# A change to a kernel

A Trainium2 kernel in raw Bass. Each change is traced through the code before it is run; then its result is given, and at the end why.

## The inputs

From the reference program:

~~~python
D_MODEL = 1024
BATCH = 1
SEQ = 512
DEPTH = 1
GRID_W = 64
CTX_LEN = 256
MIX_WIDTH = D_MODEL // 2
HEAD_DIM = 64
GQA_HEADS = MIX_WIDTH // HEAD_DIM
GQA_KV_HEADS = GQA_HEADS // 4
NA_HEADS = MIX_WIDTH // HEAD_DIM
NA_WIN_ROWS = 8
NA_WIN_COLS = 16
FOURIER_WIDTH = MIX_WIDTH
FOURIER_GROUPS = 4
FOURIER_GROUP_DIM = FOURIER_WIDTH // FOURIER_GROUPS
CONV_WIDTH = MIX_WIDTH
CONV_KERNEL = 31
N_BRANCHES = 4
N_EXPERTS = 16
N_EXPERT_GROUPS = 4
EXPERTS_PER_GROUP = N_EXPERTS // N_EXPERT_GROUPS
TOP_K = 2
EXPERT_FF = D_MODEL // 2
Q_BLOCK = 128
ROPE_THETA = 10000.0
EPS = 1e-6
ATTN_SCALE = HEAD_DIM ** -0.5
GQA_Q_WIDTH = GQA_HEADS * HEAD_DIM
GQA_KV_WIDTH = GQA_KV_HEADS * HEAD_DIM
NA_WIDTH = NA_HEADS * HEAD_DIM
PROJ_SIZES = (GQA_Q_WIDTH, GQA_KV_WIDTH, GQA_KV_WIDTH, NA_WIDTH, NA_WIDTH, NA_WIDTH,
              FOURIER_WIDTH, 2 * CONV_WIDTH, N_BRANCHES * D_MODEL)
PROJ_SPLITS = tuple(int(v) for v in np.cumsum(PROJ_SIZES)[:-1])
DEPTH_2 = 2
RET_HEADS = 4
def setup_inputs(seed=0):
    out = dict(first_inputs(seed))
    for name, value in second_inputs(seed + 1).items():
        if name != "x":
            out[name + "_2"] = value
    return out
def setup_inputs(seed=0):
    import zlib
    import numpy as np
    out = dict(_drawn_inputs(seed))
    spreads = {}
    factors = {'norm1_g': 3.274,
     'q_norm_g': 8.0,
     'k_norm_g': 8.0,
     'na_rpb': 8.0,
     'conv_b': 3.572,
     'conv_norm_g': 5.69,
     'attn_norm_w_2': 2.677,
     'ret_norm_w_2': 6.888,
     'dsa_kv_norm_w_2': 8.0,
     'final_norm_w_2': 2.669}
    for name, (base, spread) in spreads.items():
        noise = np.random.default_rng([zlib.crc32(name.encode()), seed]).standard_normal(out[name].shape)
        drawn = base * np.exp(spread * noise) if base else spread * noise
        out[name] = jnp.asarray(drawn.astype(out[name].dtype))
    for name, factor in factors.items():
        out[name] = (out[name] * factor).astype(out[name].dtype)
    return out
~~~

## The kernel

This version passes the check below. Parts that the changes do not touch are left out, as marked.

~~~python
from contextlib import ExitStack
import concourse.bass as bass
from concourse import mybir
import numpy as np
F32 = mybir.dt.float32
F32R = mybir.dt.float32r
I32 = mybir.dt.int32
ALU = mybir.AluOpType
ACT = mybir.ActivationFunctionType
AX = mybir.AxisListType
P = 128
D = 1024
S = 512
C = 256
HD = 64
NK = D // P
NT = S // P
NC = C // P
UN = 512
UK = UN // P
# ... lines 21 to 27 left out
NEXP = 16
FF = 4096
NHEADS = 16
KEYS = S + C
# ... lines 32 to 48 left out
    def at(self, name, k=1):
        v = self.n.get(name, 0) + k
        for i, adds in self.frames:
            if adds.get(name, 0):
                v = i * adds[name] + v
        return v
    def next(self, name, k=1):
        v = self.at(name, k)
        self.skip(name, k)
        return v
    def skip(self, name, k=1):
        self.n[name] = self.n.get(name, 0) + k
# ... lines 61 to 63 left out
        before = dict(self.n)
# ... lines 65 to 92 left out
def program(nc, t, out, turns, only_first=False):
    ctx = ExitStack()
    with ctx:
        def sb(name, shape, dt=F32):
            return ctx.enter_context(nc.sbuf_tensor(name, shape, dt))
        def flat(ap):
            return ap.rearrange("p a b -> p (a b)")
        sems = Sems(nc, ctx)
        X = sb("X", [P, NT, D])
# ... lines 102 to 107 left out
        ST = [sb(f"ST{i}", [P, UK, S]) for i in range(2)]
        G = sb("G", [P, NK, S])
        Z = sb("Z", [P, 4, S + 2 * PADT])
        F = sb("F", [P, 2, 512])
        AT = sb("AT", [P, 3 * KEYS])
# ... lines 113 to 116 left out
        VT = sb("VT", [P, V_ALL])
        MODP = sb("MODP", [P, 52, 2])
        MOD = MODP[:, 4:52, :]
        CF = sb("CF", [P, 2, NK, 2])
# ... lines 121 to 123 left out
        IDN = sb("IDN", [P, P])
# ... lines 125 to 131 left out
        SM = sb("SM", [P, 4, 32])
        MXA, MXB, NM, DEN, RD = (sb(n, [P, 2]) for n in ("MXA", "MXB", "NM", "DEN", "RD"))
# ... lines 134 to 137 left out
        BKP = ctx.enter_context(nc.psum_tensor("BKP", [P, 2048], F32))
        BK = [BKP[:, i * 512:(i + 1) * 512] for i in range(4)]
        SC = ctx.enter_context(nc.psum_tensor("SCP", [P, 1024], F32))
        TP = ctx.enter_context(nc.psum_tensor("TPP", [P, 1024], F32))
        FOU = [SC[:, :], BKP[:, 0:1024]]
        OB = [BK[0][:, 0:HD], BK[1][:, 0:HD]]
        OT = [BK[0][s * HD:(s + 1) * HD, :] for s in range(2)]
        SCS = [SC[:, :], BKP[:, 1024:2048]]
# ... lines 146 to 157 left out
        CTX = [flat(ST[i][:])[:, 0:D] for i in range(2)]
# ... lines 159 to 162 left out
        STB = [ST[0][:], ST[1][:], XN[:, :, 256:768]]
        RPR = G[:, 4:8, :]
        OBR = [TP[:, 0:HD], TP[:, 512:512 + HD]]
        PR = [AT[:, b * KEYS:(b + 1) * KEYS] for b in range(2)]
        SB = [AT[:, 2 * KEYS:3 * KEYS], flat(W[1][:, 2:4, :])[:, 0:KEYS]]
        PTB_1 = [(W[0][:], W[1][:, 0:2, :]), (BV[:, 0:4, :], BV[:, 4:6, :])]
        PT2 = [W[0][:], XN[:, :, 256:768]]
# ... lines 170 to 175 stand in the diff
        WOH = [[aH[:], aL[:], aH[:], WH[l][:]] for l in range(2)]
        WOL = [[WL[l][:], WL[1 - l][:], WL[l][:], aL[:]] for l in range(2)]
        TB = [TP[:, 0:512], TP[:, 512:1024], SC[:, 0:512], SC[:, 512:1024]]
        YF = F[:, 0, :]
        QX = [flat(WH[s][:])[:, 0:S] for s in range(2)]
        KX = [flat(WH[s][:])[:, S:S + KEYS] for s in range(2)]
        KL = [flat(WH[s][:])[:, S + KEYS:S + 2 * KEYS] for s in range(2)]
        MW = [W[0][:], W[1][:], G[:, 4:8, :], AT[:, 0:UK * UN].rearrange("p (k n) -> p k n", k=UK),
              BV[:, 0:4, :], BV[:, 4:8, :]]
        SQUARED = [flat(ST[0][:])[:, D:2 * D], flat(ST[1][:])[:, D:2 * D], SC[:, :], BKP[:, D:2 * D]]
# ... lines 186 to 201 left out
        CVM, CVR, CVW = AT[:, 0:512], AT[:, 512:1024], AT[:, 1152:1664]
# ... lines 203 to 211 left out
        CU, CT = G[:, 0:4, :], G[:, 4:8, :]
# ... lines 213 to 220 left out
        IX = [SEL[:, tt, 0:(tt + 1) * P] for tt in range(NT)]
# ... lines 222 to 237 left out
        YT = [XN[:, 2 + b, :] for b in range(2)]
# ... lines 239 to 256 left out
        def _(sp):
# ... lines 258 to 358 left out
            def gate_unit(u, col):
                load(gblk(GWS[u]), t["w_in"][0][:, bass.ds(col, 256)].rearrange("(k p) c -> p k c", p=P), f"side_landed{u}")
# ... lines 361 to 364 left out
            def heads(count, base, nk, bias=None, before=None, gates=None, first=True, next_bias=None):
# ... lines 366 to 369 left out
                def values(h, s):
                    load(VS[s][:, 0:nk // P, :], pick(v_d, h)[0:nk, :].rearrange("(t p) d -> p t d", p=P), f"head_landed{s}")
                if first:
                    for s in range(2):
                        if before:
                            before(s)
                        qk(base + s, s)
                    for s in range(2):
# ... lines 378 to 384 stand in the diff
                    for s in range(2):
                        sp.wait_ge(sems["head_lo"], T.next("head_lo"))
# ... lines 387 to 390 left out
                    for s in range(2):
                        if bias is None:
                            T.skip("head_nm", NT)
                        else:
# ... lines 395 to 401 stand in the diff
                if gates is not None and base == 0:
                    for u in range(2):
                        next_gates(u, gates + 2048 + 256 * u)
# ... lines 405 to 411 stand in the diff
                        sp.wait_ge(sems["head_lo"], T.next("head_lo"))
                        sp.sem_inc(sems["paused"], 1)
                        qk(base + count + s, s)
# ... lines 415 to 421 stand in the diff
                if h < 2:
                    for b in range(2):
# ... lines 424 to 439 left out
            def mixed_heads(wo):
# ... lines 441 to 444 left out
                def values(h, s):
                    load(VS[s][:, 0:NT, :], pick(v_d, h)[0:S, :].rearrange("(t p) d -> p t d", p=P), f"head_landed{s}")
# ... lines 447 to 458 left out
                def later(i):
# ... lines 460 to 465 left out
                    for s in range(2):
                        sp.wait_ge(sems["head_o"], T.next("head_o"))
# ... lines 468 to 478 left out
                sp.wait_ge(sems["head_o"], T.next("head_o", 2))
# ... lines 480 to 486 left out
            def na_bias(h, s):
# ... lines 488 to 522 left out
            def experts_weights():
                first = T.at("w_lo", 1)
                T.skip("w_lo", NUNIT)
                expert = {}
                for m, (n, p) in enumerate(UNITS):
                    own = n if p < 4 else n - 1
                    sp.wait_ge(sems["w_lo"], first + m - (0 if m < 2 else 2))
# ... lines 530 to 553 left out
            def layer(l):
# ... lines 555 to 563 left out
                load(KNW, t["dsa_kv_norm_w_2"][bass.ds(l, 1), :].to_broadcast([P, P]), "lay_landed")
                load(RNW[:], t["ret_norm_w_2"].rearrange("l h d -> l (h d)")[bass.ds(l, 1), :].to_broadcast([P, 256]), "lay_landed")
# ... lines 566 to 577 left out
                def chunk(c):
                    blk(pick(t["w_up_2"], l), c * UN)
                    for hf in range(2):
                        unit(t["w_down_2"][bass.ds(l, 1), bass.ds(c * UN, UN), hf * UN:(hf + 1) * UN]
# ... lines 582 to 588 stand in the diff
                load(GF, row(t["final_norm_w_2"], D), "gf_landed")
            for i in range(NT):
                sp.wait_ge(sems["out_ready"], T.next("out_ready"))
# ... lines 592 to 594 left out
        def _(pool):
# ... lines 596 to 630 left out
            for jb in range(4 * NK):
                pool.wait_ge(sems["gt_ev"], jb + 2)
# ... lines 633 to 676 left out
        def _(pe):
# ... lines 678 to 707 left out
            def down(paired=False):
# ... lines 709 to 711 left out
                def part(j, ks):
                    for k in ks:
# ... lines 714 to 718 left out
                        mm = pe.matmul(BK[j], aL[:, k, cols], WH[s][:, k, :], start=False, stop=k == UK - 1,
                                       skip_group_check=True)
# ... lines 721 to 749 left out
            def normed_blk(form="F", n=UN):
                def turned(k):
                    for i in range(NT):
                        mm = pe.transpose(TB[k % 4][:, i * P:(i + 1) * P], XN[:, i, k * P:(k + 1) * P], IDN[:])
                    mm.then_inc(sems["norm_tr"], 1)
# ... lines 755 to 800 left out
            def x_turned(k0):
                def go(j):
                    k = k0 + j
                    if k >= 2:
                        pe.wait_ge(sems["norm_free"], T.next("norm_free"))
                    for i in range(NT):
                        c0 = (k % 2) * 512 + i * P
                        mm = pe.transpose(TP[:, c0:c0 + P], XN[:, i, k * P:(k + 1) * P], IDN[:])
                    mm.then_inc(sems["norm_tr"], 1)
# ... lines 810 to 828 left out
            def late_sums(first):
                for i in range(first, first + 4):
                    pe.wait_ge(sems["mod_lo"], 2 * NMOD + 2 * (i + 1))
                    for j in range(4):
                        c = 512 + (i * 4 + j) * 4
                        mm = pe.matmul(TP[:, c:c + 4], LSUM[i][:, j * P:(j + 1) * P], ONES, start=True, stop=True,
                                       skip_group_check=True)
# ... lines 836 to 865 left out
            def gates(n):
                u, j, half = n // 4, n % 4 // 2, n % 2
# ... lines 868 to 870 left out
                if half == 0:
                    pe.wait_ge(sems["gt_ev"], T.next("gt_ev"))
                for k in range(half * UK, half * UK + UK):
                    for a, (wp, ap) in enumerate(((wh, hH), (wl, hH), (wh, hL))):
                        mm = pe.matmul(BK[1][:, :], wp[:, k, j * P:(j + 1) * P], ap[:, k, :], start=k == 0 and a == 0,
                                       stop=k == NK - 1 and a == 2, skip_group_check=True)
                if half == 1:
                    mm.then_inc(sems["side_mm"], 1)
            def attend(count, loads, keys, PTB, read, beside=None):
                chunks = lambda n: range(0, keys(n % NT), 512)
                def scores(n):
# ... lines 882 to 884 left out
                    nk = keys(tt)
                    for c0 in range(0, nk, 512):
                        c1 = min(nk, c0 + 512)
                        dst = SCS[n % 2][:, c0:c1]
                        pe.matmul(dst, QX[s][:, tt * P:(tt + 1) * P], KX[s][:, c0:c1], start=True, stop=False,
                                  skip_group_check=True)
                        mm = pe.matmul(dst, QX[s][:, tt * P:(tt + 1) * P], KL[s][:, c0:c1], start=False, stop=True,
# ... lines 892 to 914 stand in the diff
                        if n + 2 < 2 * NT or not last:
                            pe.wait_ge(sems[read], T.next(read))
                            scores(n + 2)
                        else:
                            T.skip(read)
                        if beside:
# ... lines 921 to 927 stand in the diff
                T.skip("head_ptc:full", 2)
                scores(0)
                scores(1)
                body(True, False)
                pe.sem_inc(sems["paused"], 1)
                if count > 4:
                    T.loop(count // 2 - 2, lambda i: body(False, False))
# ... lines 935 to 945 stand in the diff
                    s, tt = (n // NT) % 2, n % NT
                    if tt == 0:
                        pe.wait_ge(sems["head_lo"], T.next("head_lo"))
                    dst, qx = SC2[n % 2][:, 0:(tt + 1) * P], QX[s ^ l][:, tt * P:(tt + 1) * P]
                    pe.matmul(dst, qx, KX[s ^ l][:, 0:(tt + 1) * P], start=True, stop=False, skip_group_check=True)
                    pe.matmul(dst, qx, KL[s ^ l][:, 0:(tt + 1) * P], start=False, stop=True,
                              skip_group_check=True).then_inc(sems["head_s"], 1)
                def turned(n):
                    pe.wait_ge(sems["head_exp"], T.next("head_exp"))
                    pe.wait_ge(sems["head_ptc"], T.next("head_ptc:free"))
                    for kt in range(n % NT + 1):
                        c0 = n % 2 * 512 + kt * P
                        mm = pe.transpose(TP[:, c0:c0 + P], PR[n % 2][:, kt * P:(kt + 1) * P], IDN[:])
                    mm.then_inc(sems["head_pt"], 1)
                def values(s, free=True):
                    pe.wait_ge(sems["head_ptc"], T.next("head_ptc:full", NT))
                    if s == 0 and free:
                        pe.wait_ge(sems["head_y"], T.next("head_y"))
                    pe.wait_ge(sems[f"head_landed{s}"], T.next(f"head_landed{s}", 16))
                    rows = slice(s * HD, (s + 1) * HD)
                    for kt in range(NT):
                        mm = pe.matmul(OT2[rows, kt * P:S], VS[s][:, kt, :], PT2[s][:, kt, kt * P:S], start=kt == 0,
                                  stop=kt == NT - 1, skip_group_check=True)
                    if s == 1:
                        pe.wait_ge(sems["head_rd"], T.next("head_rd", 2))
                        for tt in range(NT):
                            mm = pe.matmul(RD2[:, tt * P:(tt + 1) * P], RDW[tt // 2][:, tt % 2, :, :].rearrange("p s c -> p (s c)"), IDN[:],
                                           start=True, stop=True, skip_group_check=True)
                    mm.then_inc(sems["head_o"], 1)
# ... lines 975 to 1005 left out
                def body(i):
                    first, last = i == 0, i == 5
                    for n in range(2 * NT):
                        if n + 2 < 2 * NT or not last:
                            pe.wait_ge(sems["head_nm"], T.next("head_nm"))
# ... lines 1011 to 1019 left out
                pe.sem_inc(sems["head_o"], 2)
# ... lines 1021 to 1038 left out
                pe.wait_ge(sems["head_y"], T.next("head_y"))
# ... lines 1040 to 1058 left out
            def rows_of(src, bank):
                for k in range(NK):
                    mm = pe.matmul(bank[:, k * P:(k + 1) * P], src[:, k * P:(k + 1) * P], IDN[:], start=True, stop=True,
                                   skip_group_check=True)
# ... lines 1063 to 1100 left out
            pe.matmul(TP[:, 64:128], M_ONE, RT(5).rearrange("p t e -> p (t e)"), start=True, stop=True,
                      skip_group_check=True).then_inc(sems["rt_pe"], 1)
# ... lines 1103 to 1176 left out
                    def go(j):
                        index()
                        if j == 3 and IXTURNS[u] == 5:
                            index()
# ... lines 1181 to 1264 left out
        def _(act):
# ... lines 1266 to 1289 left out
            def copies(dst, cols=UN, nj=4, ready=None, each=None):
                def go():
                    for j in range(nj):
                        out(j, nj)
                        if each:
                            each(j)
                        act.activation(dst(j), BK[j][:, 0:cols], ACT.Copy).then_inc(sems[BANKS[j]], 1)
                    for j in range(nj, 4):
                        act.sem_inc(sems[BANKS[j]], 1)
                    if ready:
                        act.wait_ge(sems[BANKS[nj - 1]], T.at(BANKS[nj - 1]))
                        act.sem_inc(sems[ready], 1)
# ... lines 1302 to 1328 left out
            def half_square(i, hf, ready):
                act.wait_ge(sems[ready], T.next(ready))
                cols = slice(hf * UN, (hf + 1) * UN)
                act.activation(XN[:, i, cols], X[:, i, cols], ACT.Square, scale=1.0 / 32,
                               accum_out=SM[:, hf, i:i + 1]).then_inc(sems["norm_ss"], 1)
            def tile_square(i, ready):
                act.wait_ge(sems[ready], T.next(ready))
                for hf in range(2):
                    cols = slice(hf * UN, (hf + 1) * UN)
                    act.activation(XN[:, i, cols], X[:, i, cols], ACT.Square, scale=1.0 / 32,
                                   accum_out=SM[:, hf, i:i + 1]).then_inc(sems["norm_ss"], 1)
            def squares(name, src, nt, ready=None):
                for i in range(nt):
                    if ready:
                        act.wait_ge(sems[ready], T.next(ready))
                    act.activation((CTN if nt == NC else XN)[:, i, :], src(i), ACT.Square, accum_out=SM[:, 0, i:i + 1]).then_inc(
# ... lines 1345 to 1348 left out
            def norms_in(i):
                if i == 0:
                    act.wait_ge(sems["ctx_landed"], T.next("ctx_landed", 16 * NC))
                    for j in range(NC):
                        act.activation(CTN[:, j, :], CTX[j], ACT.Square, accum_out=SM[:, 0, j:j + 1]).then_inc(
                            sems["norm_ss"], 1)
                if i == 2:
                    act.wait_ge(sems["norm_rd"], T.next("norm_rd"))
                    act.wait_ge(sems["x_landed"], T.next("x_landed", 16 * NT))
                    for j in range(NT):
                        act.activation(SQUARED[j], X[:, j, :], ACT.Square,
                                       accum_out=SM[:, 0, j:j + 1]).then_inc(sems["norm_ss"], 1)
# ... lines 1361 to 1372 left out
            for i in range(NMOD):
                norms_in(i)
                for m in (2 * i + 2, 2 * i + 3):
                    if m < 2 * NMOD:
                        mod_hi(m)
                    if m % 2 == 0:
                        act.wait_ge(sems["mod_used"], 2 * i + 2)
                        act.activation(F[0:4, 0, :], BK[0][0:4, :], ACT.Copy).then_inc(sems["bank_free0"], 1)
# ... lines 1381 to 1421 left out
            for g in range(4):
                act.wait_ge(sems["fo_b"], T.next("fo_b"))
                act.activation(ST[0][:, g, :], TP[:, 0:512], ACT.Copy).then_inc(sems["fo_o"], 1)
            act.wait_ge(sems["fo_o"], T.next("fo_o", 4))
            act.sem_inc(sems["st_filled0"], 1)
            def conv_gate():
                for j in range(4):
                    out(j)
                    act.activation(CT[:, j, :], BK[j], ACT.Sigmoid).then_inc(sems[BANKS[j]], 1)
# ... lines 1431 to 1437 left out
            def gates(n, first, more):
                if more or n < 4:
                    gate_hi(1 - n // 4, n % 4)
                if n % 2:
                    b = n // 2 % 2
                    act.wait_ge(sems["side_mm"], T.next("side_mm"))
                    if not first or n >= 4:
                        act.wait_ge(sems[f"gt_stored{b}"], T.next(f"gt_stored{b}", 16))
                    act.activation(F[:, b, :], BK[1], ACT.Copy).then_inc(sems["gt_ev"], 1)
            def attend(count, keys, biased, PTB, beside=None, final=False):
                def rounded(s):
                    act.wait_ge(sems[f"qk_landed{s}"], T.next(f"qk_landed{s}", 64))
                    act.activation(QX[s], QS[s][:], ACT.Copy, scale=1.0 if biased else SCALE)
                    act.activation(KX[s][:, 0:keys(NT - 1)], KS[s][:, 0:keys(NT - 1)], ACT.Copy).then_inc(sems["head_hi"], 1)
                def exponential(n):
                    nk = keys(n % NT)
                    act.wait_ge(sems["head_nm"], T.next("head_nm"))
# ... lines 1455 to 1461 stand in the diff
                        if n + 1 < 2 * NT or not last:
                            exponential((n + 1) % (2 * NT))
                        if tt == 1 and not (last and s == 1):
                            rounded(1 - s)
                        if beside:
                            beside(n, first, not (last and final))
                        if tt == 0:
                            act.wait_ge(sems["head_o"], T.next("head_o:free"))
                        for c, c0 in enumerate(range(0, keys(tt), 512)):
                            c1 = min(c0 + 512, keys(tt))
                            bank = (n if keys(tt) <= 512 else c) % 2 * 512
# ... lines 1473 to 1490 left out
            def mixed_attention(l):
                def exponential(n):
                    nk = (n % NT + 1) * P
                    act.wait_ge(sems["head_nm"], T.next("head_nm"))
                    act.activation(PR[n % 2][:, 0:nk], SB[n % 2][:, 0:nk], ACT.Exp, bias=NM[:, n % 2:n % 2 + 1], scale=-1.0,
                                   accum_out=DENS[:, n // NT, n % NT:n % NT + 1]).then_inc(sems["head_exp"], 1)
                def output(i):
                    act.wait_ge(sems["head_y"], T.next("head_y"))
                    act.activation(hH[:, bass.ds(i + 2, 1), :].rearrange("p a q -> p (a q)"), YF, ACT.Copy).then_inc(
# ... lines 1500 to 1514 left out
                def body(i, first, last):
                    for n in range(2 * NT):
# ... lines 1517 to 1521 left out
                        if tt == 0:
                            act.wait_ge(sems["head_o"], T.next("head_o:free"))
                        act.wait_ge(sems["head_pt"], T.next("head_pt"))
                        if first and n == NT:
# ... lines 1526 to 1529 left out
                        if n == 2 and not first:
# ... lines 1531 to 1538 left out
                T.skip("head_o:free", 2)
            act.sem_inc(sems["gt_ev"], 1)
            for u in range(2):
                T.skip(f"side_landed{u}", 16 * NLATE)
            for q in range(4):
# ... lines 1544 to 1549 stand in the diff
                    T.skip(b)
            def y_hi(i):
                if i == 2:
# ... lines 1553 to 1577 left out
            def spread(name):
                act.wait_ge(sems[name + "_pe"], T.next(name + "_pe"))
                act.activation(GB, SC[:], ACT.Copy).then_inc(sems[name + "_gb"], 1)
# ... lines 1581 to 1586 left out
            act.activation(A2B, SC[:], ACT.Copy).then_inc(sems["bc_gb"], 1)
# ... lines 1588 to 1595 left out
            act.activation(G2B, SC[:], ACT.Copy).then_inc(sems["bc_gb"], 1)
            split("norm", NK, hH[:])
            act.wait_ge(sems["rt_pe"], T.next("rt_pe"))
            act.activation(LG, SC[0:2 * NEXP, 0:S], ACT.Copy).then_inc(sems["rt_act"], 1)
# ... lines 1600 to 1602 left out
            def experts():
                done = T.at("gemm_done:out", 0)
                T.skip("gemm_done:out", 4 * NUNIT)
                free = T.at("gemm_done:w", 0)
                T.skip("gemm_done:w", 4 * (NUNIT - 1))
                def hi_of(m):
                    at = [s0, 1 - s0, 2, 3][m % 4]
                    act.wait_ge(sems[f"w_landed{at}"], T.next(f"w_landed{at}", 16))
                    if m == 1:
                        act.wait_ge(sems["gemm_done"], free + 4)
# ... lines 1613 to 1615 left out
                def x_hi(n, half):
                    act.wait_ge(sems["x_tr"], 2 * n + half + 1)
# ... lines 1618 to 1620 left out
                def y_out(n):
# ... lines 1622 to 1624 left out
                    for hf in range(2):
                        ins = act.activation(YT[n % 2][:, hf * 512:(hf + 1) * 512], SC[:, hf * 512:(hf + 1) * 512], ACT.Copy)
                    ins.then_inc(sems["y_evac"], 1)
# ... lines 1628 to 1630 left out
                for n, p in STEPS:
# ... lines 1632 to 1641 left out
                    if p == 4 and n < NTILE:
                        act.wait_ge(sems["gemm_done"], done + 4 * (UNIT_AT[n, 3] + 1))
                        act.activation(SIG, BK[2 * (n % 2)], ACT.Sigmoid).then_inc(sems["s_sig"], 1)
# ... lines 1645 to 1653 left out
            for i in range(NT):
                act.wait_ge(sems["x3"], T.next("x3"))
                act.activation(Y2[:, i, :], X[:, i, :], ACT.Square, scale=1.0 / 32, accum_out=SM[:, 0, i:i + 1]).then_inc(
# ... lines 1657 to 1661 left out
                act.activation(Y2[:, i, :], XN[:, i, :], ACT.Square, scale=1.0 / 32, accum_out=SM[:, 1, i:i + 1]).then_inc(
# ... lines 1663 to 1667 left out
            def layer(l):
# ... lines 1669 to 1678 left out
                def indexed(u):
                    def go(j):
                        relu()
                        if j == 3 and IXTURNS[u] == 5:
                            relu()
# ... lines 1684 to 1709 left out
                def relus(u):
                    def go():
                        for j in range(4):
                            indexed(u)(j)
# ... lines 1714 to 1798 left out
        def _(v):
# ... lines 1800 to 1804 left out
            def link(ins):
                ins.then_inc(sems[link_sem], 1)
                v.wait_ge(sems[link_sem], T.next(link_sem))
# ... lines 1808 to 1914 left out
            for m in range(2):
                ins = v.tensor_copy(CF[:, 1, :, m], TP[:, V_C + 8 * m:V_C + 8 * m + 8])
# ... lines 1917 to 1949 left out
            for r, m in ((0, 0), (1, 1)):
                ins = v.scalar_tensor_tensor(AF[:, r, :], MOD[:, 8:16, m], 1.0, VT[:, V_N1:V_N2], ALU.add, ALU.mult)
# ... lines 1952 to 2034 left out
            def conv_in():
                for j in range(4):
                    out(j)
                    v.tensor_tensor(Z[:, j, PADT:PADT + S], BK[j], CT[:, j, :], ALU.mult).then_inc(sems[BANKS[j]], 1)
                v.wait_ge(sems[BANKS[3]], T.at(BANKS[3]))
# ... lines 2040 to 2046 stand in the diff
                    v.scalar_tensor_tensor(QX[s][HD:P, :], QS[s][HD:P, :], 1.0 if bias is not None else SCALE,
                                           QX[s][HD:P, :].bitcast(F32), ALU.mult, ALU.subtract)
                    v.tensor_tensor(KL[s][:, 0:nk], KS[s][:, 0:nk], KX[s][:, 0:nk].bitcast(F32),
                                    ALU.subtract).then_inc(sems["head_lo"], 1)
                def top(n, bias):
                    nk = keys(n % NT)
                    if n % NT == 0 and load_incs:
                        v.wait_ge(sems[f"bias_landed{n // NT}"], T.next(f"bias_landed{n // NT}", load_incs))
                    v.wait_ge(sems["head_s"], T.next("head_s"))
                    c = n % 2
                    if bias is None:
                        ins = v.tensor_reduce(NM[:, c:c + 1], SCS[c][:, 0:nk], AX.X, ALU.max, negate=True)
                    else:
# ... lines 2060 to 2092 stand in the diff
                if other is None:
                    body(0, True, False, bias, bias)
                else:
                    body(0, True, False, bias, bias)
                    body(1, False, False, bias, other)
                    bias = other
                done = 1 if other is None else 2
# ... lines 2100 to 2113 stand in the diff
                c = slice(q * 512, (q + 1) * 512)
                v.wait_ge(sems["side_hi"], T.next("side_hi"))
                v.tensor_tensor(GWL[u][:, c], GWS[u][:, c], GWH[u][:, c].bitcast(F32), ALU.subtract).then_inc(sems["side_lo"], 1)
            def conv_taps(j0):
                def go(i, n):
                    if n < 4 or j0 == 0 or not (isinstance(i, int) and i == 3):
                        gate_lo(1 - n // 4, n % 4)
                    if isinstance(i, int) and i * 2 * NT + n == NTAP:
                        return
                    at = n if isinstance(i, int) and i == 0 else i * (2 * NT) + n
                    for j in (j0, j0 + 1):
                        x, w = Z[:, j, bass.ds(at, S)], CW[:, j, bass.ds(at, 1)]
                        if isinstance(i, int) and i == 0 and n == 0:
                            ins = v.tensor_scalar(CU[:, j, :], x, w, None, ALU.mult)
                        else:
                            ins = v.scalar_tensor_tensor(CU[:, j, :], x, w, CU[:, j, :], ALU.mult, ALU.add)
                    link(ins)
# ... lines 2131 to 2137 stand in the diff
                v.tensor_tensor(KL[s ^ l][:, 0:S], KS[s][:, 0:S], KX[s ^ l][:, 0:S].bitcast(F32),
                                ALU.subtract).then_inc(sems["head_lo"], 1)
            def mixed_attention(l, chosen, dilated, beside):
                def top(n, bias):
# ... lines 2142 to 2145 left out
                    v.tensor_tensor_reduce(SB[c][:, 0:nk], SC2[c][:, 0:nk], bias(tt), -SCALE, -TAKEN, ALU.add, ALU.min,
                                           NM[:, c:c + 1]).then_inc(sems["head_nm"], 1)
                def inverse(s):
                    v.wait_ge(sems["head_exp"], T.at("head_exp"))
                    link(v.reciprocal(RDS[:, s, :], DENS[:, s, :]))
                    for half in range(2):
                        ins = v.tensor_copy(RDW[half][:, :, s, :],
                                            RDS[:, s, 2 * half:2 * half + 2].unsqueeze(2).to_broadcast([P, 2, HD]))
                    ins.then_inc(sems["head_rd"], 1)
                def put(i):
                    v.wait_ge(sems["head_o"], T.next("head_o"))
                    link(v.tensor_copy(YF, RD2))
                    v.tensor_tensor(YF, OT2, YF, ALU.mult).then_inc(sems["head_y"], 1)
# ... lines 2159 to 2183 left out
                def body(i, first, last, bias, bias_next):
                    for n in range(2 * NT):
                        s, tt = n // NT, n % NT
                        if not (first and n == 0):
                            v.wait_ge(sems["head_exp"], T.next("head_exp"))
                        if n + 1 < 2 * NT or not last:
                            top((n + 1) % (2 * NT), bias if n + 1 < 2 * NT else bias_next)
                        if n == 0 and not first:
                            v.wait_ge(sems["head_o"], T.next("head_o"))
# ... lines 2193 to 2211 left out
                v.wait_ge(sems["head_exp"], T.next("head_exp"))
                v.wait_ge(sems["head_o"], T.next("head_o"))
# ... lines 2214 to 2232 left out
            def na_bias(s, tt, sc, sb, least):
                if tt == 0:
                    link(v.scalar_tensor_tensor(ES[s][:], ES[s][:], 1 / SCALE,
                                                MSK[:].unsqueeze(1).to_broadcast([P, 14, 64]), ALU.mult, ALU.add))
                    v.sem_inc(sems["paused"], 1)
                j0 = 2 * (NT - 1 - tt)
                c = tt % 2
                add_min(sb[:, 0:S], sc[:, 0:S], flat(ES[s][:, j0:j0 + 8, :]), MXA[:, c:c + 1])
# ... lines 2241 to 2247 stand in the diff
            def y_lo(i):
                v.wait_ge(sems["yb_hi"], T.next("yb_hi"))
                v.tensor_tensor(YL[i], YS[i], YH[i].bitcast(F32), ALU.subtract).then_inc(sems["yb_used"], 1)
            def conv_square():
                for j in range(4):
                    ins = v.tensor_scalar(CU[:, j, :], CU[:, j, :], VT[:, V_CB + j:V_CB + j + 1], None, ALU.add)
                link(ins)
                v.tensor_tensor(CT, CU, CU, ALU.mult).then_inc(sems["cv_step"], 1)
            def conv_norm():
                v.wait_ge(sems["cv_pe"], T.next("cv_pe"))
                link(v.tensor_scalar(CVM, SC[:, 0:512], 1.0 / 512, EPS, ALU.mult, ALU.add))
                v.sem_inc(sems["cv_step"], 1)
                rsqrt(CVR, CVM, CVW)
            def conv_scale():
                for j in range(4):
                    ins = v.scalar_tensor_tensor(CU[:, j, :], CU[:, j, :], VT[:, V_CG + j:V_CG + j + 1], CVR,
                                                 ALU.mult, ALU.mult)
                link(ins)
# ... lines 2266 to 2270 left out
            def gated(i, hb):
                def go():
                    v.wait_ge(sems["act_ready"], 2 * i + hb + 1)
                    for j in range(4):
                        dst = BV[:, hb * 4 + j, :] if i == 0 else F[:, j % 2, :]
                        out(j)
                        v.tensor_tensor(dst, BK[j], GTS[hb][:, j, :], ALU.mult).then_inc(sems[BANKS[j]], 1)
                        if i:
                            v.wait_ge(sems[BANKS[j]], T.at(BANKS[j]))
                            link(v.tensor_tensor(BV[:, hb * 4 + j, :], BV[:, hb * 4 + j, :], F[:, j % 2, :], ALU.add))
                    v.wait_ge(sems[BANKS[3]], T.at(BANKS[3]))
                    v.sem_inc(sems["side_used"], 1)
# ... lines 2283 to 2309 left out
            for dst, src in ((flat(ST[0][:])[:, D:2 * D], AF[:, 2, :]), (flat(ST[1][:])[:, 0:D], MOD[:, 24:24 + NK, 0]),
                             (flat(ST[1][:])[:, D:2 * D], MOD[:, 40:40 + NK, 0])):
                ins = v.tensor_copy(dst.rearrange("p (k c) -> p k c", k=NK), src.unsqueeze(2).to_broadcast([P, NK, P]))
# ... lines 2313 to 2316 left out
            def add_x(hb, gain, ready=None):
                def go():
                    for j in range(4):
                        if ready and j:
                            v.sem_inc(sems[ready], 1)
                        xs = X[:, j, hb * UN:(hb + 1) * UN]
                        out(j)
                        if gain:
                            v.tensor_tensor(F[:, j % 2, :], BK[j], GB[:, hb * UN:(hb + 1) * UN], ALU.mult).then_inc(
                                sems[BANKS[j]], 1)
                            v.wait_ge(sems[BANKS[j]], T.at(BANKS[j]))
                            link(v.tensor_tensor(xs, xs, F[:, j % 2, :], ALU.add))
                        else:
                            v.tensor_tensor(xs, xs, BK[j], ALU.add).then_inc(sems[BANKS[j]], 1)
                            if ready:
                                v.wait_ge(sems[BANKS[j]], T.at(BANKS[j]))
                    if ready:
                        v.sem_inc(sems[ready], 1)
                return go
            def add_out(hb):
                def go():
                    for j in range(4):
                        xs = X[:, j, hb * UN:(hb + 1) * UN]
                        out(j)
                        v.tensor_tensor(F[:, j % 2, :], BK[j], GB[:, hb * UN:(hb + 1) * UN], ALU.mult).then_inc(
                            sems[BANKS[j]], 1)
                        v.wait_ge(sems[BANKS[j]], T.at(BANKS[j]))
                        link(v.tensor_tensor(xs, xs, F[:, j % 2, :], ALU.add))
                        v.sem_inc(sems["x2"], 1)
                        if hb and j:
                            tile_norm(j - 1, 5 if j == 1 else 1)
                    if hb:
                        tile_norm(3, 1)
# ... lines 2350 to 2383 left out
            for e in range(NEXP):
                ins = v.memset(SM[:, 3, e:e + 1], float(NEXP - e))
# ... lines 2386 to 2467 left out
                def go():
                    for j in range(4):
                        out(j)
                        if j >= 2:
                            v.wait_ge(sems["hid_lo"], T.next("hid_lo"))
                        make(F[:, j % 2, :], j).then_inc(sems[BANKS[j]], 1)
                        if j:
                            rest(j - 1)
                    rest(3)
                    v.wait_ge(sems["hid_lo"], T.next("hid_lo", 2))
# ... lines 2478 to 2679 left out
                    def go():
                        for j in range(NT):
                            out(j)
                            xs = X[:, j, hf * UN:(hf + 1) * UN]
                            v.tensor_tensor(xs, xs, BK[j], ALU.add).then_inc(sems[BANKS[j]], 1)
                            v.wait_ge(sems[BANKS[j]], T.at(BANKS[j]))
                            v.sem_inc(sems["x4"], 1)
                            if hf == 1 and l == 0:
                                tile_norm(j, 5 if j == 0 else 1)
                            if hf == 1 and l == 1:
                                y = root(j, "norm", 5 if j == 0 else 1)
                                if j == 0:
                                    v.wait_ge(sems["gf_landed"], T.next("gf_landed", 16))
                                v.scalar_tensor_tensor(XN[:, j, :], X[:, j, :], y, GF, ALU.mult, ALU.mult).then_inc(
                                    sems["out_ready"], 1)
# ... lines 2695 to 2722 left out
    count = ((diff >= 0) & (diff <= 128)).astype(int) + ((diff >= 0) & (diff % 4 == 0)) + ((diff >= 0) & (diff % 16 == 0))
# ... lines 2724 to 2772 left out
~~~

## The check

Each version is built for the chip and then run in the instruction-level simulator with its race detector on. The run must end, and the outputs must be finite and agree with the reference within bounds. A version can fail by a data race, a semaphore race, a deadlock, NaN or inf, wrong values, a read of memory that it has not written, or a refusal by the build. The simulator fills memory that was never written with NaN and refuses most reads of bytes that still belong to an earlier tile. The race detector takes semaphore waits and drains, with what follows from them, as order. Queue order serves between TensorE's matmuls and transposes, except in the row-tile case below; on another engine it does not order a compute instruction's write after an earlier compute instruction's read, whatever the distance. It also counts as data races, when nothing orders them, two engines on one PSUM bank and 32-partition quadrant, reads included; two matmuls from different row tiles of one tiling mode into one bank and quadrant; and two Pool instructions in which different Q7 cores both read or both write the same 16 partitions, the cores being counted from each operand's start partition. A wait on an engine's compute instruction covers its earlier compute instructions. Most reads of SBUF or PSUM bytes last written under another tensor's name are refused, padding included.

## Change 1, to the kernel above

~~~diff
--- before.py
+++ after.py
@@ -170,6 +170,8 @@
         SC2, OT2, RD2 = [SC[:, 0:512], BK[2]], BK[0], BK[1]
         DENS, RDS = (F[:, 1, c * 8:c * 8 + 8].rearrange("p (s t) -> p s t", s=2) for c in range(2))
         TINY = F[:, 1, 16:17]
+        DENA, RDA = (AF[:, r, :].rearrange("p (s t) -> p s t", s=2) for r in (3, 0))
+        RDP = [SC[:, 768:1024], BKP[:, 1792:2048]]
         RDW = [AT[:, c:c + 256].rearrange("p (t s c) -> p t s c", t=2, s=2) for c in (512, 1280)]
         WO2 = [BK[3], SC[:, 512:1024]]
         WOR = [ST[0][:], ST[1][:], G[:, 4:8, :], G[:, 0:4, :]]
@@ -378,7 +380,7 @@
                         if bias is not None:
                             bias(s, s)
                         values(base + s, s)
-                T.skip("head_oe", 2)
+                T.skip("head_o", 2)
                 def later(i):
                     if gates is not None:
                         next_gates(0, i * 512 + (gates + 512))
@@ -395,7 +397,7 @@
                             sp.wait_ge(sems["head_nm"], T.next("head_nm", NT))
                             sp.sem_inc(sems["paused"], 1)
                             bias(i * 2 + (2 + s), s)
-                        sp.wait_ge(sems["head_oe"], T.next("head_oe"))
+                        sp.wait_ge(sems["head_o"], T.next("head_o"))
                         sp.sem_inc(sems["paused"], 1)
                         values(i * 2 + (base + 2 + s), s)
                 T.loop(count // 2 - 1, later)
@@ -405,7 +407,7 @@
                 T.skip("head_nm", 2 * NT)
                 if next_bias is None:
                     T.skip("head_lo", 2)
-                    sp.wait_ge(sems["head_oe"], T.next("head_oe", 2))
+                    sp.wait_ge(sems["head_o"], T.next("head_o", 2))
                     sp.sem_inc(sems["paused"], 1)
                 else:
                     for s in range(2):
@@ -415,7 +417,7 @@
                     for s in range(2):
                         next_bias(s, s)
                     for s in range(2):
-                        sp.wait_ge(sems["head_oe"], T.next("head_oe"))
+                        sp.wait_ge(sems["head_o"], T.next("head_o"))
                         sp.sem_inc(sems["paused"], 1)
                         values(base + count + s, s)
             def retention_head(h, s):
@@ -582,7 +584,6 @@
                              .rearrange("a k n -> (a k) n"))
                 sp.sem_inc(sems["paused"], 1)
                 T.loop(FF // UN, chunk)
-            T.skip("head_o", 2 * 10)
             if not only_first:
                 for l in range(2):
                     layer(l)
@@ -892,23 +893,31 @@
                                        skip_group_check=True)
                     mm.then_inc(sems["head_s"], 1)
                 def turned(n):
-                    pe.wait_ge(sems["head_pn"], T.next("head_pn"))
+                    pe.wait_ge(sems["head_exp"], T.next("head_exp") if read == "head_nm" else T.at("head_exp", 0))
                     for c, c0 in enumerate(chunks(n)):
                         pe.wait_ge(sems["head_ptc"], T.next("head_ptc:free"))
                         bank = (n if len(chunks(n)) == 1 else c) % 2 * 512
                         for k0 in range(c0, min(c0 + 512, keys(n % NT)), P):
                             mm = pe.transpose(TP[:, bank + k0 - c0:bank + k0 - c0 + P], PR[n % 2][:, k0:k0 + P], IDN[:])
                         mm.then_inc(sems["head_pt"], 1)
-                def values(s):
+                def values(s, free=True):
                     done = sum(len(chunks(tt)) for tt in range(NT))
                     pe.wait_ge(sems["head_ptc"], T.next("head_ptc:full", done))
-                    pe.wait_ge(sems["head_oe"], T.next("head_oe"))
+                    if s == 0 and free:
+                        pe.wait_ge(sems["head_y"], T.next("head_y"))
                     pe.wait_ge(sems[f"head_landed{s}"], T.next(f"head_landed{s}", 16 * loads))
                     nk = keys(NT - 1) // P
                     for kt in range(nk):
                         q0 = kt * P if keys(0) == P else 0
                         mm = pe.matmul(OT[s][:, q0:S], VS[s][:, kt, :], PTB[s][kt // 4][:, kt % 4, q0:S], start=kt == 0,
                                        stop=kt == nk - 1, skip_group_check=True)
+                    if s == 1:
+                        pe.wait_ge(sems["head_rd"], T.next("head_rd", 2))
+                        for tt in range(NT):
+                            for hd in range(2):
+                                mm = pe.matmul(RDP[tt // 2][hd * HD:(hd + 1) * HD, tt % 2 * P:(tt % 2 + 1) * P],
+                                               RDA[:, hd, tt:tt + 1].to_broadcast([P, HD]), IDN[:],
+                                               start=True, stop=True, skip_group_check=True)
                     mm.then_inc(sems["head_o"], 1)
                 def body(first, last):
                     for n in range(2 * NT):
@@ -921,7 +930,7 @@
                             beside(n)
                         turned(n)
                         if n % NT == 0 and not (first and n == 0):
-                            values(1 if n == 0 else 0)
+                            values(1 if n == 0 else 0, not first)
                 for b in BANKS:
                     pe.wait_ge(sems[b], T.at(b))
                 pe.sem_inc(sems["head_o"], 2)
@@ -935,11 +944,10 @@
                 body(False, True)
                 values(1)
                 T.skip("head_ptc:free", 2)
-                pe.wait_ge(sems["head_oe"], T.next("head_oe", 2))
+                pe.wait_ge(sems["head_y"], T.next("head_y"))
             attend(8, 1, lambda tt: KEYS, PTB_1, "head_exp", gates)
             T.skip("head_nm", 8 * NT)
             attend(8, 1, lambda tt: KEYS, PTB_1, "head_nm", gates)
-            T.skip("head_exp", 8 * NT)
             T.skip("side_used", 8)
             def mixed_attention(l):
                 def scores(n):
@@ -1455,7 +1463,7 @@
                     src = SB[n % 2] if biased else SCS[n % 2]
                     act.activation(PR[n % 2][:, 0:nk], src[:, 0:nk], ACT.Exp, bias=NM[:, n % 2:n % 2 + 1],
                                    scale=-1.0 if biased else 1.0,
-                                   accum_out=DEN[:, n % 2:n % 2 + 1]).then_inc(sems["head_exp"], 1)
+                                   accum_out=DENA[:, n // NT, n % NT:n % NT + 1]).then_inc(sems["head_exp"], 1)
                 def body(last, first=False):
                     for n in range(2 * NT):
                         s, tt = n // NT, n % NT
@@ -1544,6 +1552,7 @@
                 gate_hi(0, q)
             attend(8, lambda tt: KEYS, False, PTB_1, gates)
             attend(8, lambda tt: KEYS, True, PTB_1, gates, True)
+            T.skip("head_y", 8)
             hi(G[:, 4:8, :])
             def skip_banks():
                 for b in BANKS:
@@ -2040,7 +2049,7 @@
             v.wait_ge(sems["rpb_stored"], T.at("rpb_stored", 16 * 8))
             link(v.memset(Z[:], 0.0))
             blk(conv_in, False)
-            def attend(count, keys, bias, put_out, load_incs, other=None, beside=None):
+            def attend(count, keys, bias, stage, load_incs, other=None, beside=None):
                 def remainders(s):
                     nk = keys(NT - 1)
                     v.wait_ge(sems["head_hi"], T.next("head_hi"))
@@ -2060,33 +2069,34 @@
                         v.sem_inc(sems["paused"], 1)
                         ins = bias(n // NT, n % NT, SCS[c], SB[c], NM[:, c:c + 1])
                     ins.then_inc(sems["head_nm"], 1)
-                def normalise(n):
-                    c, nk = n % 2, keys(n % NT)
-                    v.wait_ge(sems["head_exp"], T.next("head_exp"))
-                    link(v.reciprocal(RD[:, c:c + 1], DEN[:, c:c + 1]))
-                    v.tensor_scalar(PR[c][:, 0:nk], PR[c][:, 0:nk], RD[:, c:c + 1], None, ALU.mult).then_inc(
-                        sems["head_pn"], 1)
-                def put(i, s):
-                    v.wait_ge(sems["head_o"], T.next("head_o"))
-                    put_out(i, s)
+                def inverse(s):
+                    v.wait_ge(sems["head_exp"], T.at("head_exp"))
+                    v.reciprocal(RDA[:, s, :], DENA[:, s, :]).then_inc(sems["head_rd"], 1)
+                def put(i):
+                    dst = ST[stage][:, bass.ds(i, 1), :].rearrange("p a q -> p (a q)")
+                    v.wait_ge(sems["head_o"], T.next("head_o", 2))
+                    for half in range(2):
+                        ins = v.tensor_copy(dst[:, half * 256:(half + 1) * 256], RDP[half])
+                    link(ins)
+                    v.tensor_tensor(dst, BK[0], dst, ALU.mult).then_inc(sems["head_y"], 1)
+                    T.skip("head_y")
                 def body(i, first, last, bias, bias_next):
                     for n in range(2 * NT):
                         s, tt = n // NT, n % NT
+                        if not (first and n == 0):
+                            v.wait_ge(sems["head_exp"], T.next("head_exp"))
                         if n + 1 < 2 * NT or not last:
                             top((n + 1) % (2 * NT), bias if n + 1 < 2 * NT else bias_next)
-                        normalise(n)
+                        if tt == NT - 1:
+                            inverse(s)
                         if beside:
                             beside(i, n)
-                        if tt == 1:
-                            if not (last and s == 1):
-                                remainders(1 - s)
-                            if s == 1:
-                                put(i, 0)
-                            elif not first:
-                                put(i - 1, 1)
+                        if tt == 1 and not (last and s == 1):
+                            remainders(1 - s)
+                        if n == 1 and not first:
+                            put(i - 1)
                 v.wait_ge(sems["w_lo"], T.at("w_lo", 0))
                 v.sem_inc(sems["head_go"], 1)
-                v.sem_inc(sems["head_oe"], 2)
                 T.skip("head_o", 2)
                 remainders(0)
                 top(0, bias)
@@ -2100,14 +2110,9 @@
                 v.sem_inc(sems["paused"], 1)
                 T.loop(count // 2 - 1 - done, lambda i: body(i + done, False, False, bias, bias))
                 body(count // 2 - 1, False, True, bias, bias)
-                put(count // 2 - 1, 1)
-                T.skip("head_oe", count + 2)
-                v.wait_ge(sems["head_oe"], T.at("head_oe", 0))
-            def to_stage(b):
-                def go(i, s):
-                    v.tensor_copy(ST[b][s * HD:(s + 1) * HD, bass.ds(i, 1), :].rearrange("p a q -> p (a q)"),
-                                  OT[s]).then_inc(sems["head_oe"], 1)
-                return go
+                v.wait_ge(sems["head_exp"], T.next("head_exp"))
+                put(count // 2 - 1)
+                v.wait_ge(sems["head_y"], T.at("head_y", 0))
             v.wait_ge(sems["fo_b"], T.next("fo_b", 4))
             v.wait_ge(sems["st_written1"], T.at("st_written1", stored(STORES_1, 1, "nv")))
             def gate_lo(u, q):
@@ -2131,7 +2136,7 @@
                 return go
             for q in range(4):
                 gate_lo(0, q)
-            attend(8, lambda tt: KEYS, None, to_stage(1), 0, beside=conv_taps(0))
+            attend(8, lambda tt: KEYS, None, 1, 0, beside=conv_taps(0))
             def mixed_remainders(s, l):
                 v.wait_ge(sems["head_hi"], T.next("head_hi"))
                 v.tensor_tensor(QX[s ^ l][HD:P, :], QS[s][HD:P, :], QX[s ^ l][HD:P, :].bitcast(F32), ALU.subtract)
@@ -2241,7 +2246,7 @@
                 link(add_min(sb[:, S:KEYS], sc[:, S:KEYS], RNW[:], MXB[:, c:c + 1]))
                 return v.tensor_tensor(least, MXA[:, c:c + 1], MXB[:, c:c + 1], ALU.min)
             v.wait_ge(sems["st_written0"], T.at("st_written0", stored(STORES_1, 0, "fourier")))
-            attend(8, lambda tt: KEYS, na_bias, to_stage(0), 16 * 2, beside=conv_taps(2))
+            attend(8, lambda tt: KEYS, na_bias, 0, 16 * 2, beside=conv_taps(2))
             v.sem_inc(sems["na_done"], 1)
             link(v.memset(ONE, 1.0))
             lo(G[:, 4:8, :])
~~~

### Trace

1. The diff in order:
- Names: `DENA`, `RDA` are rows 3 and 0 of `AF`, viewed [P,2,4]. `RDP` is `SC[:, 768:1024]` and `BKP[:, 1792:2048]`.
- SP: waits on `head_oe` become waits on `head_o`, and the late `T.skip("head_o", 20)` goes.
- PE: `turned` waits on `head_exp` instead of `head_pn`. `values` gains `free`, a `head_y` wait, a `head_rd` wait and eight broadcast matmuls into `RDP`. The closing wait moves to `head_y`, and the `head_exp` skip goes.
- ACT: `accum_out` goes into `DENA`, and `head_y` gains a skip of 8.
- DVE: `normalise` becomes `inverse`, `put` scales a pair of heads into `ST[stage]`, `to_stage` goes, and both call sites pass a stage number.

2. PSUM geometry. A bank is 512 fp32 columns. `SCS[0]` is `SC[:, :]`, with scores in columns 0:768 because KEYS = 512 + 256. The second SC bank therefore holds scores in 512:768 and `RDP[0]` in 768:1024. `SCS[1]` is `BKP[:, 1024:2048]`, with scores in BKP 1024:1792; `RDP[1]` at 1792:2048 lies in bank 3 beside scores 1536:1792. The columns are disjoint, but the banks are shared. The new matmuls write partitions 0-63 and 64-127, so all four quadrants. The Trainium skill's PSUM page says that two engines on one bank and quadrant at once collide even at disjoint columns. Whether waits separate them is traced in steps 6 and 7.

3. Accumulation bits. Could a new `start=True` clear the bits of an open score group? `scores(n)` issues its start and stop matmuls together for each `c0`, and `values` runs only after `turned`, so no group is open in those banks. PE order closes this. `OT` in BK[0] is finished at `kt == nk - 1` before the broadcasts start.

4. Operands and counts. `RDA[:, hd, tt:tt+1].to_broadcast([P, HD])` against `IDN[:]` gives 64 output rows by 128 columns, matching `RDP[tt//2][hd*64:..., 128 columns]`. `v.tensor_tensor(dst, BK[0], dst, ...)` has one PSUM input. The reciprocal is SBUF to SBUF.
`inverse(0)` runs at n=3, when DVE has waited up to `head_exp` 3. `T.at("head_exp")` defaults to k=1, so it waits for 4: all four tiles of the head. `inverse(1)` waits for 8 likewise. The sums are complete.
Is `DENA` overwritten early? `exp(0)` of the next pair follows its `top(0)` at n=7, behind `inverse(0)` at n=3. `exp(4)` follows a `top(4)` issued after `inverse(1)`, and its `head_nm` wait covers earlier DVE work. This closes. Other uses of `AF` rows 0 and 3 between here and the norms stand in left-out lines.

5. Hangs. `values(1)` of pair 0 runs in the next body's n=0 and needs `head_rd` 2, given by `inverse(1)` at DVE n=7. Before that, DVE runs `top(0)` of the next pair, whose scores PE issued at n=6. ACT's copies of tile 7 need `head_pt` from PE's n=7, already issued. `put(0)` at DVE n=1 needs `head_o` up by two, from `values(0)` and `values(1)`, both reachable. `values(0)` of pair 1 at PE n=4 waits on `head_y` from that `put`; `free=False` skips it in the first body. The last `values(1)` and last `put` follow the same chain. The closing PE wait is met by the last `put`. No cycle appears.

6. Is DVE's score read ordered against PE's broadcast writes? Take the first unbiased attend and the second body, local n.
PE's previous n=7 issued `scores(n + 2)`, which is the new tile 1, into `SCS[1]` with a `head_s` increment. PE n=0 waits on `head_exp` for the new exp(0), issues `scores(2)` into `SCS[0]`, runs `turned(0)`, then `values(1)`. That waits on `head_ptc` for old tile 7's copies, on the landed values and on `head_rd`, then writes `RDP[0]` and `RDP[1]`.
DVE after `inverse(1)` runs n=0: it waits on exp(7) of the old pair, then `top(1)` does `tensor_reduce(..., SCS[c][:, 0:nk])` with c=1, a read of BKP banks 2 and 3. The `head_rd` increment precedes `top(1)`, so it does not cover it.
Could PE's exp(0) wait cover it? exp(0) depends on `top(0)`, not `top(1)`. Do the copy waits cover it? In ACT's order at n=7, the printed `exponential((n + 1) % (2 * NT))` is exp(0), then come tile 7's copies; exp(1) comes at the next n=0, later than the copies PE waits for. So `top(1)` and ACT's exp(1), both reading `SCS[1]` in bank 3, have no order with the matmuls into `RDP[1]`.
Likewise `top(2)` at DVE n=1 needs only `head_s` of `scores(2)`, issued before `values(1)`, and reads the SC bank that `RDP[0]` is being written in.

7. The reverse direction: is `put`'s read ordered against later scores? `put(0)` at DVE n=1 waits on `head_o`, then copies `RDP[0]` and `RDP[1]`. PE's n=1 waits on `head_exp` for exp(1) only and issues `scores(3)` into `SCS[1]`, writing bank 3 for its 512:768 chunk. exp(1) follows `top(1)`, which precedes `put`. PE's first `head_y` wait after that is at n=4. So `scores(3)` writes bank 3 while the `RDP[1]` copy may read it. `scores(4)` at n=2 waits on exp(2), which needs `top(2)`, and on `head_lo` from `remainders(1)`, both also before `put`, so `RDP[0]` is exposed too.

8. The second attend. With `read="head_nm"`, `scores(3)` waits on `head_nm` of tile 1, again earlier than `put`. The biased `top` still reads `sc[:, S:KEYS]` in the same banks, so both patterns repeat. By contrast, `mixed_attention` puts `RD2` in BK[1] while its scores sit in `SC[:, 0:512]` and BK[2], so its results share no bank with scores.

9. SP side. `head_o` begins at 2 by `pe.sem_inc(sems["head_o"], 2)` and SP skips 2, so reloading `VS[s]` waits for that head's `values`. The `values(1)` increment sits on the last broadcast, and a wait on it covers the earlier matmuls. This closes.

10. Weighing. Arithmetic, counts and progress hold in the printed lines. Steps 6 and 7 leave cross-engine accesses to one PSUM bank and all quadrants unordered, in every pair after the first. The overlap is structural, and the detector counts bank sharing with reads included. The forecast is a data race by PSUM bank conflict, around the first `values(1)` of the unbiased attend.

Verdict before the run: it fails with a data race (chance of passing: 6 in 100).

### Result

The version failed with a data race.

~~~text
PsumBankConflict: PSUM bank conflict (core 0): PE WRITE(BKP) and the earlier Activation READ(BKP) both use PSUM bank 3, partitions 0-31, and nothing orders them: the earlier instruction is Activation instruction #155 and engine PE is only synchronized with Activation instructions through #154.
Prior Instruction I-12493 : ACT Activation wait:S[head_nm]>=R[Activation_tmp_12490] out=[dt.float32@AT_set+768:[[2304, 128], [1, 768]], dt.float32@AF_set+25:[[32, 128], [1, 1]]] in=[dt.float32@BKP_set+1024:[[2048, 128], [1, 768]], dt.float32@NM_set+1:[[2, 128], [1, 1]], 1, 0] func=ActivationFunctionType.Exp  update:S[head_exp]++1
Current Instruction I-3483 :  PE Matmult out=[dt.float32@BKP_set+1792:[[2048, 64], [1, 128]]] in=[dt.float32@IDN_set:[[128, 128], [1, 128]], dt.float32@AF_set+2:[[32, 128], [0, 64]]] start_tensor_calc=True stop_tensor_calc=True tile_size=(128, 64) tile_position=(0, 0) 
~~~

## Trying a fix

Step 6 found it: the read is tile 1's `exponential` of `SCS[1]` (BKP+1024, `DENA` at AF+25); the write is the `RDP[1]` broadcast for `tt` 2 (BKP+1792). Both use bank 3. The repair needs a bank without scores: `BK[0]`, once DVE has copied the output out.

~~~diff
--- before.py
+++ after.py
@@ -172,5 +172,4 @@
         TINY = F[:, 1, 16:17]
         DENA, RDA = (AF[:, r, :].rearrange("p (s t) -> p s t", s=2) for r in (3, 0))
-        RDP = [SC[:, 768:1024], BKP[:, 1792:2048]]
         RDW = [AT[:, c:c + 256].rearrange("p (t s c) -> p t s c", t=2, s=2) for c in (512, 1280)]
         WO2 = [BK[3], SC[:, 512:1024]]
@@ -912,12 +911,13 @@
                         mm = pe.matmul(OT[s][:, q0:S], VS[s][:, kt, :], PTB[s][kt // 4][:, kt % 4, q0:S], start=kt == 0,
                                        stop=kt == nk - 1, skip_group_check=True)
-                    if s == 1:
-                        pe.wait_ge(sems["head_rd"], T.next("head_rd", 2))
-                        for tt in range(NT):
-                            for hd in range(2):
-                                mm = pe.matmul(RDP[tt // 2][hd * HD:(hd + 1) * HD, tt % 2 * P:(tt % 2 + 1) * P],
-                                               RDA[:, hd, tt:tt + 1].to_broadcast([P, HD]), IDN[:],
-                                               start=True, stop=True, skip_group_check=True)
                     mm.then_inc(sems["head_o"], 1)
+                def inverses():
+                    pe.wait_ge(sems["head_rd"], T.next("head_rd", 3))
+                    for tt in range(NT):
+                        for hd in range(2):
+                            mm = pe.matmul(BK[0][hd * HD:(hd + 1) * HD, tt * P:(tt + 1) * P],
+                                           RDA[:, hd, tt:tt + 1].to_broadcast([P, HD]), IDN[:],
+                                           start=True, stop=True, skip_group_check=True)
+                    mm.then_inc(sems["head_pn"], 1)
                 def body(first, last):
                     for n in range(2 * NT):
@@ -932,4 +932,6 @@
                         if n % NT == 0 and not (first and n == 0):
                             values(1 if n == 0 else 0, not first)
+                        if n == 1 and not first:
+                            inverses()
                 for b in BANKS:
                     pe.wait_ge(sems[b], T.at(b))
@@ -944,4 +946,5 @@
                 body(False, True)
                 values(1)
+                inverses()
                 T.skip("head_ptc:free", 2)
                 pe.wait_ge(sems["head_y"], T.next("head_y"))
@@ -2076,7 +2079,6 @@
                     dst = ST[stage][:, bass.ds(i, 1), :].rearrange("p a q -> p (a q)")
                     v.wait_ge(sems["head_o"], T.next("head_o", 2))
-                    for half in range(2):
-                        ins = v.tensor_copy(dst[:, half * 256:(half + 1) * 256], RDP[half])
-                    link(ins)
+                    v.tensor_copy(dst, BK[0]).then_inc(sems["head_rd"], 1)
+                    v.wait_ge(sems["head_pn"], T.next("head_pn"))
                     v.tensor_tensor(dst, BK[0], dst, ALU.mult).then_inc(sems["head_y"], 1)
                     T.skip("head_y")
~~~

No broadcast touches a score bank any more. `head_rd` rises three times a pair, so `inverses` follows both reciprocals and the copy; `head_pn` orders the product, and `head_y` frees `BK[0]`. PE reaches `inverses` at n=1 after issuing what `put` needs, so no cycle appears. The risks are left-out waits, a hidden use of `head_pn` or of rows 0 and 3 of `AF`, and later faults that the first run never reached. They weigh less than the closed order. Chance of passing: 77 in 100.

The patched version passed the check.

The run confirms that the factors in `BK[0]` end the conflict and that the new waits neither race nor hang in the simulator; the patched version was not run on a chip. The patch cures the fault and keeps the rest of the change. It gives up the broadcasts inside `values(1)`: they now wait for DVE's copy, and the product waits for them. No hunk was tested alone. The try's "needs a bank without scores" is too strong: waits that order the broadcasts and `put`'s reads against every score access could also serve, but they were not tried.

## Why change 1 failed

The deciding rule, in the message and on the Trainium skill's PSUM page, is bank × quadrant, not address. Before the change only score matmuls wrote these banks during `attend`, and `scores(n + 2)` waits for the reader of tile n, which used the same half.

A chip would be harmed where the accesses overlap in time: the page reports `PSUM_COLLISION` and wrong read data even at disjoint columns. Whether and how often they would overlap was not measured.

The trace in hindsight. Step 6 decided it, naming exp(1) against the matmuls into `RDP[1]`.

Step 6 is false in "needs only `head_s` of `scores(2)`": DVE at n=1 also waits on `head_exp`, for the new exp(0), which still leaves `RDP[0]` unordered.

Step 8 is false in "both patterns repeat" for the ACT half: in the biased attend, exp reads `SB[n % 2]`, not PSUM; only the DVE reads recur.

The DVE conflicts of step 6, and those of steps 7 and 8, were not reported, since the run stopped at its first conflict. The patched version has none of them: no score bank holds factors, and in PSUM `put` reads only `BK[0]`. Step 4's other uses of `AF` rest on left-out lines.

To carry over. When matmul results are parked in the spare columns of a PSUM bank that other engines also use, compare whole banks and quadrants. Check that the write is ordered against every other engine's access there, prefetched readers included, and that later matmuls into the bank are ordered after the read of the parked results.
